# A change to a kernel

A Trainium2 kernel in Tile. Each change is traced through the code before it is run; then its result is given, and at the end why.

## The inputs

From the reference program:

~~~python
D_MODEL = 1024
BATCH = 1
SEQ = 512
DEPTH = 2
DEC_BATCH = 1
DEC_SEQ = 512
PAST_LEN = 128
N_MIXERS = 2
EXPAND = 2
D_INNER = EXPAND * D_MODEL
N_HEADS = 8
DA_HEAD_DIM = D_INNER // (2 * N_HEADS)
DA_V_DIM = 2 * DA_HEAD_DIM
DA_QK_WIDTH = 2 * N_HEADS * DA_HEAD_DIM
DA_IN = 2 * DA_QK_WIDTH + 2 * D_INNER
ROPE_THETA = 10000.0
Q_BLOCK = 128
RET_QK_DIM = D_MODEL // N_HEADS
RET_V_DIM = D_INNER // N_HEADS
RET_QK_WIDTH = N_HEADS * RET_QK_DIM
RET_IN = 2 * RET_QK_WIDTH + 2 * D_INNER
RET_CHUNK = 128
RET_ROT_BASE = 10000.0
N_ATTN_LAYERS = (DEPTH + 1) // 2
N_RET_LAYERS = DEPTH // 2
NORM_EPS = 1e-6
SUBLN_EPS = 1e-5
kernel_name = "diffattn_retnet_bidir_encoder"
_drawn_inputs = setup_inputs
def setup_inputs(seed: int = 0) -> dict:
    key = jax.random.key(seed)
    ks = jax.random.split(key, 16)
    f32 = jnp.float32
    base_decay = jnp.log(-jnp.log1p(-(2.0 ** (-5.0 - jnp.arange(N_HEADS, dtype=f32)))))
    return {
        "x_prompt": jax.random.normal(ks[0], (BATCH, SEQ, D_MODEL), f32),
        "x_sample": jax.random.normal(ks[1], (DEC_BATCH, DEC_SEQ, D_MODEL), f32),
        "norm_g": 1.0 + 0.02 * jax.random.normal(ks[2], (DEPTH, D_MODEL), f32),
        "da_w_in": jax.random.normal(ks[3], (N_ATTN_LAYERS, D_MODEL, DA_IN), f32) * D_MODEL ** -0.5,
        "da_lambda_q1": 0.1 * jax.random.normal(ks[4], (N_ATTN_LAYERS, DA_HEAD_DIM), f32),
        "da_lambda_k1": 0.1 * jax.random.normal(ks[5], (N_ATTN_LAYERS, DA_HEAD_DIM), f32),
        "da_lambda_q2": 0.1 * jax.random.normal(ks[6], (N_ATTN_LAYERS, DA_HEAD_DIM), f32),
        "da_lambda_k2": 0.1 * jax.random.normal(ks[7], (N_ATTN_LAYERS, DA_HEAD_DIM), f32),
        "da_subln_g": 1.0 + 0.02 * jax.random.normal(ks[8], (N_ATTN_LAYERS, DA_V_DIM), f32),
        "da_w_out": jax.random.normal(ks[9], (N_ATTN_LAYERS, D_INNER, D_MODEL), f32) * D_INNER ** -0.5,
        "ret_w_in": jax.random.normal(ks[10], (N_RET_LAYERS, D_MODEL, RET_IN), f32) * D_MODEL ** -0.5,
        "ret_decay_fwd": base_decay[None] + 0.1 * jax.random.normal(ks[11], (N_RET_LAYERS, N_HEADS), f32),
        "ret_decay_bwd": base_decay[None] + 0.1 * jax.random.normal(ks[12], (N_RET_LAYERS, N_HEADS), f32),
        "ret_subln_g": 1.0 + 0.02 * jax.random.normal(ks[13], (N_RET_LAYERS, RET_V_DIM), f32),
        "ret_w_out": jax.random.normal(ks[14], (N_RET_LAYERS, D_INNER, D_MODEL), f32) * D_INNER ** -0.5,
        "final_norm_g": 1.0 + 0.02 * jax.random.normal(ks[15], (D_MODEL,), f32),
    }
def setup_inputs(seed=0):
    import zlib
    import numpy as np
    out = dict(_drawn_inputs(seed))
    spreads = {}
    factors = {'da_lambda_q1': 6.61, 'da_subln_g': 5.263, 'ret_subln_g': 5.626, 'final_norm_g': 2.862}
    for name, (base, spread) in spreads.items():
        noise = np.random.default_rng([zlib.crc32(name.encode()), seed]).standard_normal(out[name].shape)
        drawn = base * np.exp(spread * noise) if base else spread * noise
        out[name] = __import__('jax').numpy.asarray(drawn.astype(out[name].dtype))
    for name, factor in factors.items():
        out[name] = (out[name] * factor).astype(out[name].dtype)
    return out
~~~

## The kernel

This version passes the check below.

~~~python
import math
from contextlib import ExitStack
import concourse.bass as bass
import concourse.tile as tile
from concourse import mybir
from concourse._compat import with_exitstack
F32 = mybir.dt.float32
F32R = mybir.dt.float32r
AF = mybir.ActivationFunctionType
ALU = mybir.AluOpType
AX = mybir.AxisListType
P = 128
S = 512
D = 1024
KT = D // P
NT = S // P
NH = 8
NG = 2
DI = 2048
SC = P ** -0.5
EPS = 1e-6
SUB_EPS = 1e-5
LAMBDA_INIT = 0.8 - 0.6 * math.exp(-0.3 * 0)
PASSES = ((0, 0), (0, 1), (1, 0))
@with_exitstack
def trunk_kernel(
    ctx: ExitStack,
    tc: tile.TileContext,
    x_prompt, x_sample, norm_g, da_w_in, lq1, lk1, lq2, lk2, da_subln_g, da_w_out,
    ret_w_in, decay_fwd, decay_bwd, ret_subln_g, ret_w_out, final_norm_g,
    rope_tab, rot_tab, ident_in, dist_in,
    y_prompt, y_sample,
):
    nc = tc.nc
    xs = (x_prompt, x_sample)
    ys = (y_prompt, y_sample)
    cp = ctx.enter_context(tc.tile_pool(name="cp", bufs=1))
    wk = ctx.enter_context(tc.tile_pool(name="wk", bufs=2))
    pj = ctx.enter_context(tc.tile_pool(name="pj", bufs=4, space=bass.MemoryType.PSUM))
    sc = ctx.enter_context(tc.tile_pool(name="sc", bufs=1, space=bass.MemoryType.PSUM))
    cnt = [0]
    def nm(s):
        cnt[0] += 1
        return f"{s}_{cnt[0]}"
    def raw_t(shape):
        return wk.tile(shape, F32, tag="raw", name=nm("raw"), bufs=3)
    def ws_t(shape):
        return wk.tile(shape, F32R, tag="ws", name=nm("ws"), bufs=4)
    def pj_t():
        return pj.tile([P, S], F32, tag="pj", name=nm("pj"))
    def tmp_t(dt=F32):
        return wk.tile([P, S], F32, tag="sw", name=nm("sw"), bufs=1)
    def col(n=1, tag="c", bufs=2):
        return wk.tile([P, n], F32, tag=tag, name=nm(tag), bufs=bufs)
    ident = cp.tile([P, P], F32, tag="ident", name="ident")
    nc.sync.dma_start(ident, ident_in)
    xnat = []
    for g in range(NG):
        for t in range(NT):
            xt = cp.tile([P, D], F32, tag=f"qk{4 * g + t}", name=nm("xnat"))
            nc.sync.dma_start(xt, xs[g][0, t * P:(t + 1) * P, :])
            xnat.append(xt)
    rows = wk.tile([P, P], F32, tag="on", name="rows")
    nc.scalar.dma_start(rows[0:16, :], norm_g.rearrange("l (k p) -> (l k) p", p=P))
    nc.scalar.dma_start(rows[16:18, :], da_subln_g.rearrange("l (k p) -> (l k) p", p=P))
    nc.scalar.dma_start(rows[18:20, :], ret_subln_g.rearrange("l (k p) -> (l k) p", p=P))
    cos = cp.tile([P, S], F32, tag="cos", name="cos1")
    sin = cp.tile([P, S], F32, tag="sin", name="sin1")
    nc.scalar.dma_start(cos, rope_tab[0])
    nc.scalar.dma_start(sin, rope_tab[1])
    lv = wk.tile([P, 4, P], F32, tag="sw", name="lv", bufs=1)
    for i, l in enumerate((lq1, lk1, lq2, lk2)):
        nc.scalar.dma_start(lv[:, i, :], l[0:1, :].partition_broadcast(P))
    dec = cp.tile([P, 2, NH], F32, tag="dec", name="dec")
    nc.scalar.dma_start(dec[:, 0, :], decay_fwd[0:1, :].partition_broadcast(P))
    nc.scalar.dma_start(dec[:, 1, :], decay_bwd[0:1, :].partition_broadcast(P))
    ones = cp.tile([P, P], F32, tag="ones", name="ones")
    nc.vector.memset(ones, 1.0)
    mhalf = cp.tile([P, NT], F32, tag="mhalf", name="mhalf")
    nc.vector.memset(mhalf, -0.5)
    gps = pj_t()
    nc.tensor.transpose(gps[:, 0:20], rows[0:20, :], ident[0:20, 0:20])
    gcol = cp.tile([P, 20], F32, tag="gcol", name="gcol")
    nc.vector.tensor_copy(gcol[:, 0:16], gps[:, 0:16])
    nc.vector.tensor_scalar(gcol[:, 16:18], gps[:, 16:18], 0.5 * (1.0 - LAMBDA_INIT), None, op0=ALU.mult)
    nc.vector.tensor_scalar(gcol[:, 18:20], gps[:, 18:20], 0.5, None, op0=ALU.mult)
    xT = [cp.tile([P, KT, S], F32, tag=f"xT{g}", name=f"xT{g}") for g in range(NG)]
    def make_h(g, layer, rstd):
        hT = cp.tile([P, 2, KT, S], F32R, tag=f"hT{g}", name=nm(f"hT{g}"))
        R = pj_t()
        for t in range(NT):
            dg = wk.tile([P, P], F32, tag="on", name=nm("dg"), bufs=2)
            nc.vector.tensor_scalar(dg, ident, rstd[:, t:t + 1], None, op0=ALU.mult)
            nc.tensor.matmul(R[:, t * P:(t + 1) * P], ones, dg, start=True, stop=True)
        for k in range(KT):
            if k % 2 == 0:
                hh = cp.tile([P, 2, S], F32, tag=f"p{k // 2 % 2}", name=nm("h"))
            h = hh[:, k % 2, :]
            nc.vector.scalar_tensor_tensor(
                h, xT[g][:, k, :], gcol[:, layer * KT + k:layer * KT + k + 1], R,
                op0=ALU.mult, op1=ALU.mult)
            nc.scalar.copy(hT[:, 0, k, :], h)
            eng = nc.gpsimd if k % 2 == 0 else nc.vector
            eng.tensor_tensor(hT[:, 1, k, :], h, hT[:, 0, k, :].bitcast(F32), op=ALU.subtract)
        return hT
    def junk(n):
        return wk.tile([P, n], F32, tag="th", name=nm("junk"), bufs=1)
    def rstd_of(ss, n, eps, bufs=2):
        m = col(n, tag=f"ms{n}", bufs=bufs)
        nc.vector.tensor_scalar(m, ss, 1.0 / D, eps, op0=ALU.mult, op1=ALU.add)
        r = col(n, tag=f"rstd{n}", bufs=bufs)
        nc.gpsimd.tensor_tensor(r, m, mhalf[:, 0:n], op=ALU.pow)
        return r
    def sumsq_nat(src2, t, ss2):
        for i in range(2):
            nc.scalar.activation(junk(S), src2[i], AF.Square, accum_out=ss2[:, i, t:t + 1])
    hT = []
    for g in range(NG):
        ss2 = wk.tile([P, 2, NT], F32, tag="ss2", name=nm("ss2"))
        for t in range(NT):
            xt = xnat[4 * g + t]
            sumsq_nat([xt[:, 0:S], xt[:, S:D]], t, ss2)
        for k in range(KT):
            ps = pj_t()
            for t in range(NT):
                nc.tensor.transpose(ps[:, t * P:(t + 1) * P], xnat[4 * g + t][:, k * P:(k + 1) * P], ident)
            nc.vector.tensor_copy(xT[g][:, k, :], ps)
        ss = col(NT, tag="ss")
        nc.vector.tensor_tensor(ss, ss2[:, 0, :], ss2[:, 1, :], op=ALU.add)
        hT.append(make_h(g, 0, rstd_of(ss, NT, EPS)))
    lp = wk.tile([P, 2, P], F32, tag="on", name="lp", bufs=2)
    nc.vector.tensor_tensor(lp[:, 0, :], lv[:, 0, :], lv[:, 1, :], op=ALU.mult)
    nc.vector.tensor_tensor(lp[:, 1, :], lv[:, 2, :], lv[:, 3, :], op=ALU.mult)
    ls = cp.tile([P, 2], F32, tag="ls", name="ls")
    nc.vector.tensor_reduce(ls, lp, op=ALU.add, axis=AX.X)
    nc.scalar.activation(ls, ls, AF.Exp)
    neglam = cp.tile([P, 1], F32, tag="neglam", name="neglam")
    nc.vector.tensor_tensor(neglam, ls[:, 1:2], ls[:, 0:1], op=ALU.subtract)
    nc.vector.tensor_scalar(neglam, neglam, -LAMBDA_INIT, None, op0=ALU.add)
    lr = cp.tile([P, 2, NH], F32, tag="lr", name="lr")
    nc.scalar.activation(lr, dec, AF.Exp)
    nc.vector.tensor_scalar(lr[:, 0, :], lr[:, 0, :], -1.0, None, op0=ALU.mult)
    def load_cols(w, c0, deint=False):
        out = []
        for half in range(2):
            r = raw_t([P, 4, P])
            nc.sync.dma_start(
                r, w[half * 512:(half + 1) * 512, c0:c0 + P].rearrange("(k p) c -> p k c", p=P))
            s = ws_t([P, 2, 4, P])
            if deint:
                rv = r.rearrange("p k (i two) -> p k two i", two=2)
                hv = s[:, 0].rearrange("p k (two i) -> p k two i", two=2)
                lo = s[:, 1].rearrange("p k (two i) -> p k two i", two=2)
            else:
                rv, hv, lo = r, s[:, 0], s[:, 1]
            nc.scalar.copy(hv, rv)
            nc.gpsimd.tensor_tensor(lo, rv, hv.bitcast(F32), op=ALU.subtract)
            out.append(s)
        return out
    def proj_steps(w, c0, evac, deint=False, piece=6):
        ws = load_cols(w, c0, deint)
        n = 0
        for g in range(NG):
            ps = pj_t()
            for k in range(KT):
                for i, (a, b) in enumerate(PASSES):
                    nc.tensor.matmul(
                        ps, ws[k // 4][:, a, k % 4, :], hT[g][:, b, k, :],
                        start=(k == 0 and i == 0), stop=(k == KT - 1 and i == 2))
                    n += 1
                    if k == KT - 1 and i == 2:
                        evac(g, ps)
                    if n % piece == 0:
                        yield
    def proj_T(w, c0, evac, deint=False):
        for _ in proj_steps(w, c0, evac, deint):
            pass
    def rope(dst, ps):
        t2 = wk.tile([P, S], F32, tag="sw", name=nm("t2"), bufs=1)
        t1 = wk.tile([P, S], F32, tag="t1", name=nm("t1"), bufs=1)
        nc.vector.tensor_tensor(t2[0:64, :], ps[64:128, :], sin[64:128, :], op=ALU.mult)
        nc.vector.tensor_tensor(t2[64:128, :], ps[0:64, :], sin[0:64, :], op=ALU.mult)
        nc.vector.tensor_tensor(t1, ps, cos, op=ALU.mult)
        nc.gpsimd.tensor_tensor(t1, t1, t2, op=ALU.add)
        nc.scalar.copy(dst[:, 0, :], t1)
        nc.gpsimd.tensor_tensor(dst[:, 1, :], t1, dst[:, 0, :].bitcast(F32), op=ALU.subtract)
    def proj_v(w, c0):
        vt = [wk.tile([P, 2, NT, 256], F32R, tag=f"v{g}", name=nm("v"), bufs=1) for g in range(NG)]
        pss = [[pj_t() for _ in range(2)] for _ in range(NG)]
        for q in range(4):
            r = raw_t([P, 2, 256])
            nc.sync.dma_start(
                r, w[q * 256:(q + 1) * 256, c0:c0 + 256].rearrange("(k p) c -> p k c", p=P))
            s = ws_t([P, 2, 2, 256])
            nc.scalar.copy(s[:, 0], r)
            nc.gpsimd.tensor_tensor(s[:, 1], r, s[:, 0].bitcast(F32), op=ALU.subtract)
            for kl in range(2):
                k = 2 * q + kl
                for g in range(NG):
                    for t in range(NT):
                        ps = pss[g][t // 2]
                        for i, (a, b) in enumerate(PASSES):
                            nc.tensor.matmul(
                                ps[:, (t % 2) * 256:(t % 2) * 256 + 256],
                                hT[g][:, b, k, t * P:(t + 1) * P], s[:, a, kl, :],
                                start=(k == 0 and i == 0 and t % 2 == 0),
                                stop=(k == KT - 1 and i == 2), skip_group_check=True)
        for g in range(NG):
            for u in range(2):
                ps = pss[g][u].rearrange("p (t e) -> p t e", t=2)
                nc.scalar.copy(vt[g][:, 0, 2 * u:2 * u + 2, :], ps)
                nc.vector.tensor_tensor(
                    vt[g][:, 1, 2 * u:2 * u + 2, :], ps,
                    vt[g][:, 0, 2 * u:2 * u + 2, :].bitcast(F32), op=ALU.subtract)
        return vt
    def new_sg():
        return [wk.tile([P, 2, S], F32, tag=f"sg{g}", name=nm("sg"), bufs=1) for g in range(NG)]
    def gate_steps(w, c0, e, sg):
        def ev(g, ps):
            th = junk(S)
            nc.scalar.activation(th, ps, AF.Tanh, scale=0.5)
            nc.vector.scalar_tensor_tensor(
                sg[g][:, e, :], th, 1.0, ps, op0=ALU.add, op1=ALU.mult)
        return proj_steps(w, c0 + e * P, ev)
    def run(gen):
        for _ in gen:
            pass
    def step(gen, n=1):
        for _ in range(n):
            next(gen, None)
    def norm_o(o, scale_col):
        ss = col(tag="css")
        if scale_col is None:
            nc.scalar.activation(junk(256), o, AF.Square, accum_out=ss)
        else:
            nc.scalar.activation(junk(256), o, AF.Square, scale=scale_col, accum_out=ss)
        rs = col(tag="crs")
        nc.gpsimd.tensor_scalar(ss, ss, 256 * SUB_EPS, None, op0=ALU.add)
        nc.gpsimd.tensor_tensor(rs, ss, mhalf[:, 0:1], op=ALU.pow)
        rr = col(tag="crr")
        if scale_col is None:
            nc.vector.tensor_scalar(rr, rs, 16.0, None, op0=ALU.mult)
        else:
            nc.vector.tensor_scalar(rr, rs, scale_col, 16.0, op0=ALU.mult, op1=ALU.mult)
        on = wk.tile([P, 256], F32, tag="on", name=nm("on"), bufs=2)
        nc.scalar.activation(on, o, AF.Copy, scale=rr)
        return on
    def gate_o(on, sg, oT, t):
        tp = sc.tile([P, S], F32, tag="tp", name=nm("tpo"))
        for e in range(2):
            nc.tensor.transpose(tp[:, e * P:(e + 1) * P], on[:, e * P:(e + 1) * P], ident)
        og = wk.tile([P, 2, P], F32, tag="og", name=nm("og"), bufs=1)
        nc.vector.tensor_tensor(
            og, tp[:, 0:256].rearrange("p (e q) -> p e q", e=2), sg[:, :, t * P:(t + 1) * P], op=ALU.mult)
        hi = oT[:, 0, :, t * P:(t + 1) * P]
        nc.scalar.copy(hi, og)
        nc.gpsimd.tensor_tensor(oT[:, 1, :, t * P:(t + 1) * P], og, hi.bitcast(F32), op=ALU.subtract)
    def new_oT():
        return [wk.tile([P, 2, 2, S], F32R, tag=f"oT{g}", name=nm("oT"), bufs=1) for g in range(NG)]
    def out_proj(w, h, gc, oT, after=None):
        ws = []
        def weights(q):
            r = raw_t([P, 2, 256])
            nc.sync.dma_start(
                r, w[h * 256:(h + 1) * 256, q * 256:(q + 1) * 256].rearrange("(e p) c -> p e c", p=P))
            s = ws_t([P, 2, 2, 256])
            for e in range(2):
                g1 = gcol[:, gc + e:gc + e + 1]
                nc.scalar.activation(s[:, 0, e, :], r[:, e, :], AF.Copy, scale=g1)
                nc.vector.scalar_tensor_tensor(
                    s[:, 1, e, :], r[:, e, :], g1, s[:, 0, e, :].bitcast(F32),
                    op0=ALU.mult, op1=ALU.subtract)
            ws.append(s)
        def unit(q, m, g):
            dm = 2 * q + m
            ps = pj_t()
            n = 0
            for e in range(2):
                for a, b in PASSES:
                    nc.tensor.matmul(ps, ws[q][:, a, e, m * P:(m + 1) * P], oT[g][:, b, e, :],
                                     start=(n == 0), stop=(n == 5))
                    n += 1
            nc.vector.tensor_tensor(xT[g][:, dm, :], ps, xT[g][:, dm, :], op=ALU.add)
        if after is None:
            for q in range(4):
                weights(q)
                for m in range(2):
                    for g in range(NG):
                        unit(q, m, g)
            return
        for q in range(4):
            weights(q)
        for g in range(NG):
            ssp = sc.tile([P, 8], F32, tag="o", name=nm("ssp"))
            for q in range(4):
                for m in range(2):
                    unit(q, m, g)
                    sum_sq(g, 2 * q + m, ssp)
            after(g, ssp)
    def sum_sq(g, dm, ssp):
        sq = wk.tile([P, S], F32, tag=("sw", "t1")[dm % 2], name=nm("sq"), bufs=1)
        nc.scalar.activation(sq, xT[g][:, dm, :], AF.Square)
        for t in range(NT):
            nc.tensor.matmul(ssp[:, 2 * t:2 * t + 2], sq[:, t * P:(t + 1) * P], ones[:, 0:2],
                             start=(dm == 0 and t == 0), stop=(dm == KT - 1), skip_group_check=True)
    def rstd_ps(ssp):
        return rstd_of(ssp.rearrange("p (t two) -> p t two", two=2)[:, :, 0], NT, EPS)
    def qk_t(i):
        return cp.tile([P, 2, S], F32R, tag=f"qk{i}", name=nm("qk"))
    w1 = da_w_in[0]
    wo1 = da_w_out[0]
    def qk_steps(h, c, qk):
        j, which = c // 2, c % 2
        def ev(g, ps):
            d = qk_t(4 * g + 2 * j + which)
            qk[g, j, which] = d
            rope(d, ps)
        return proj_steps(w1, which * DI + (2 * h + j) * P, ev)
    qk_next = {}
    run(qk_steps(0, 0, qk_next))
    for h in range(NH):
        qk, qk_next = qk_next, {}
        for c in range(1, 4):
            run(qk_steps(h, c, qk))
        vt = proj_v(w1, 2 * DI + h * 256)
        sg = new_sg()
        run(gate_steps(w1, 3 * DI + h * 256, 0, sg))
        fill = gate_steps(w1, 3 * DI + h * 256, 1, sg)
        oT = new_oT()
        tiles = [(g, t) for g in range(NG) for t in range(NT)]
        st = [{} for _ in tiles]
        def stage_a(i):
            g, t = tiles[i]
            p = cp.tile([P, 2, S], F32, tag=f"p{i % 2}", name=nm("p"))
            sm = col(2, tag="sm")
            for j in range(2):
                s = sc.tile([P, S], F32, tag="sc", name=nm("sc"), bufs=2)
                for n, (a, b) in enumerate(PASSES):
                    nc.tensor.matmul(
                        s, qk[g, j, 0][:, a, t * P:(t + 1) * P], qk[g, j, 1][:, b, :],
                        start=(n == 0), stop=(n == 2))
                nm2 = col(tag="nm")
                nc.vector.tensor_reduce(nm2, s, op=ALU.max, axis=AX.X, negate=True)
                nb = col(tag="nb")
                nc.vector.tensor_scalar(nb, nm2, SC, None, op0=ALU.mult)
                nc.scalar.activation(p[:, j, :], s, AF.Exp, scale=SC, bias=nb, accum_out=sm[:, j:j + 1])
            rc = col(2, tag="rc", bufs=4)
            nc.vector.reciprocal(rc, sm)
            cc = col(tag="cc")
            nc.vector.tensor_scalar(cc, sm[:, 0:1], rc[:, 1:2], neglam, op0=ALU.mult, op1=ALU.mult)
            nc.vector.scalar_tensor_tensor(p[:, 0, :], p[:, 1, :], cc, p[:, 0, :],
                                           op0=ALU.mult, op1=ALU.add)
            st[i].update(p=p, rc=rc)
        def stage_t(i):
            p = st[i]['p']
            tp = sc.tile([P, S], F32, tag="tp", name=nm("tpa"))
            for j in range(NT):
                nc.tensor.transpose(tp[:, j * P:(j + 1) * P], p[:, 0, j * P:(j + 1) * P], ident)
            aT = cp.tile([P, 2, S], F32R, tag=f"aT{i % 2}", name=nm("aT"))
            nc.scalar.copy(aT[:, 0, :], tp)
            nc.vector.tensor_tensor(aT[:, 1, :], tp, aT[:, 0, :].bitcast(F32), op=ALU.subtract)
            st[i]['aT'] = aT
        def stage_b(i):
            g, t = tiles[i]
            aT = st[i]['aT']
            o = sc.tile([P, 256], F32, tag="o", name=nm("o"))
            n = 0
            for a, b in PASSES:
                for j in range(NT):
                    nc.tensor.matmul(o, aT[:, a, j * P:(j + 1) * P], vt[g][:, b, j, :],
                                     start=(n == 0), stop=(n == 11))
                    n += 1
            st[i]['on'] = norm_o(o, st[i]['rc'][:, 0:1])
        def stage_c(i):
            g, t = tiles[i]
            gate_o(st[i]['on'], sg[g], oT[g], t)
        N = len(tiles)
        fill2 = qk_steps(h + 1, 0, qk_next) if h + 1 < NH else iter(())
        for i in range(N + 2):
            if i < N:
                stage_a(i)
            step(fill)
            if i >= N - 1:
                step(fill2, 3)
            if 0 <= i - 1 < N:
                stage_t(i - 1)
            if 0 <= i - 2:
                if i == 2:
                    step(fill, 1)
                stage_c(i - 2)
            if 0 <= i - 1 < N:
                stage_b(i - 1)
        run(fill)
        run(fill2)
        if h < NH - 1:
            out_proj(wo1, h, 16, oT)
        else:
            hT2 = []
            out_proj(wo1, h, 16, oT, lambda g, ssp: hT2.append(make_h(g, 1, rstd_ps(ssp))))
            hT = hT2
    w2 = ret_w_in[0]
    wo2 = ret_w_out[0]
    cos = cp.tile([P, S], F32, tag="cos", name="cos2")
    sin = cp.tile([P, S], F32, tag="sin", name="sin2")
    nc.sync.dma_start(cos, rot_tab[0])
    nc.sync.dma_start(sin, rot_tab[1])
    def ret_qk_steps(h, which, qk):
        def ev(g, ps):
            d = qk_t(2 * g + which)
            qk[g, which] = d
            rope(d, ps)
        return proj_steps(w2, which * D + h * P, ev, deint=True)
    fg = None
    def finish(g, ssp):
        rstd = rstd_ps(ssp)
        for t in range(NT):
            y = cp.tile([P, D], F32, tag=f"qk{4 * g + t}", name=nm("y"))
            for i in range(2):
                ps = pj_t()
                for k in range(4):
                    nc.tensor.transpose(
                        ps[:, k * P:(k + 1) * P], xT[g][:, 4 * i + k, t * P:(t + 1) * P], ident)
                nc.vector.scalar_tensor_tensor(
                    y[:, i * S:(i + 1) * S], ps, rstd[:, t:t + 1], fg[:, i * S:(i + 1) * S],
                    op0=ALU.mult, op1=ALU.mult)
            nc.sync.dma_start(ys[g][0, t * P:(t + 1) * P, :], y)
    qk_next = {}
    run(ret_qk_steps(0, 0, qk_next))
    for h in range(NH):
        qk, qk_next = qk_next, {}
        run(ret_qk_steps(h, 1, qk))
        Fd = cp.tile([P, 896], F32, tag="p0", name=nm("F"))
        nc.sync.dma_start(Fd, dist_in)
        mid = wk.tile([P, P], F32, tag="og", name=nm("mid"), bufs=1)
        mid2 = wk.tile([P, P], F32, tag="on", name=nm("mid2"), bufs=2)
        nc.vector.tensor_scalar(mid, Fd[:, 384:512], 0.0, lr[:, 0, h:h + 1], op0=ALU.max, op1=ALU.mult)
        nc.vector.tensor_scalar(mid2, Fd[:, 384:512], 0.0, lr[:, 1, h:h + 1], op0=ALU.min, op1=ALU.mult)
        nc.vector.tensor_tensor(mid, mid, mid2, op=ALU.add)
        nc.scalar.activation(Fd[:, 0:384], Fd[:, 0:384], AF.Exp, scale=lr[:, 1, h:h + 1])
        nc.scalar.activation(Fd[:, 512:896], Fd[:, 512:896], AF.Exp, scale=lr[:, 0, h:h + 1])
        nc.scalar.activation(Fd[:, 384:512], mid, AF.Exp)
        vt = proj_v(w2, 2 * D + h * 256)
        sg = new_sg()
        oT = new_oT()
        fill = [gate_steps(w2, 2 * D + DI + h * 256, e, sg) for e in range(2)]
        aTs = {}
        for g in range(NG):
            for j in range(NT):
                s = sc.tile([P, S], F32, tag="sc", name=nm("s2"), bufs=2)
                for i, (a, b) in enumerate(PASSES):
                    nc.tensor.matmul(s, qk[g, 1][:, a, j * P:(j + 1) * P], qk[g, 0][:, b, :],
                                     start=(i == 0), stop=(i == 2))
                t1 = wk.tile([P, S], F32, tag="t1", name=nm("rt"), bufs=1)
                nc.vector.scalar_tensor_tensor(
                    t1, s, SC, Fd[:, 384 - P * j:896 - P * j], op0=ALU.mult, op1=ALU.mult)
                tag = f"qk{4 + j}" if g == 0 else ("p1", "aT0", "aT1", "qk1")[j]
                aT = cp.tile([P, 2, S], F32R, tag=tag, name=nm("aTr"))
                nc.scalar.copy(aT[:, 0, :], t1)
                nc.vector.tensor_tensor(aT[:, 1, :], t1, aT[:, 0, :].bitcast(F32), op=ALU.subtract)
                aTs[g, j] = aT
                step(fill[g], 2)
        for f in fill:
            run(f)
        fill2 = ret_qk_steps(h + 1, 0, qk_next) if h + 1 < NH else iter(())
        tiles = [(g, t) for g in range(NG) for t in range(NT)]
        ons = {}
        for i in range(len(tiles) + 2):
            if i < len(tiles):
                g, t = tiles[i]
                if i % 2 == 0:
                    o = sc.tile([P, 256], F32, tag="o", name=nm("o"))
                else:
                    o = sc.tile([P, 256], F32, tag="sc", name=nm("o"), bufs=2)
                n = 0
                for a, b in PASSES:
                    for j in range(NT):
                        nc.tensor.matmul(o, aTs[g, j][:, a, t * P:(t + 1) * P], vt[g][:, b, j, :],
                                         start=(n == 0), stop=(n == 11))
                        n += 1
                ons[i] = norm_o(o, None)
            step(fill2)
            if i >= 2:
                g, t = tiles[i - 2]
                gate_o(ons[i - 2], sg[g], oT[g], t)
        run(fill2)
        if h < NH - 1:
            out_proj(wo2, h, 18, oT)
        else:
            fg = cp.tile([P, D], F32, tag="p0", name="fg")
            nc.sync.dma_start(fg, final_norm_g.rearrange("(a d) -> a d", a=1).partition_broadcast(P))
            out_proj(wo2, h, 18, oT, finish)
_INS = ['x_prompt', 'x_sample', 'norm_g', 'da_w_in', 'da_lambda_q1', 'da_lambda_k1', 'da_lambda_q2',
        'da_lambda_k2', 'da_subln_g', 'da_w_out', 'ret_w_in', 'ret_decay_fwd', 'ret_decay_bwd',
        'ret_subln_g', 'ret_w_out', 'final_norm_g']
_OUTS = [((1, S, D), 'float32'), ((1, S, D), 'float32')]
def _tables():
    import numpy as np
    pos = np.arange(S, dtype=np.float32)[:, None]
    def tab(inv):
        ang = (pos * inv[None, :].astype(np.float32)).astype(np.float32).astype(np.float64)
        c = np.cos(ang).astype(np.float32).T
        s = np.sin(ang).astype(np.float32).T
        return np.ascontiguousarray(np.stack([np.concatenate([c, c]), np.concatenate([s, -s])]))
    half = P // 2
    inv1 = (10000.0 ** (-np.arange(0, P, 2, dtype=np.float64) / P)).astype(np.float32)
    lin = (np.arange(half, dtype=np.float32) / np.float32(half - 1)).astype(np.float64)
    inv2 = np.float32(1.0) / (10000.0 ** lin).astype(np.float32)
    dist = np.arange(896, dtype=np.float32)[None, :] - 384.0 - np.arange(P, dtype=np.float32)[:, None]
    return [("rope", tab(inv1)), ("rot", tab(inv2)), ("ident", np.eye(P, dtype=np.float32)),
            ("dist", np.ascontiguousarray(dist.astype(np.float32)))]
def kernel(**inputs):
    import numpy as _np
    import concourse.bacc as _bacc
    import concourse.tile as _tile
    from concourse import mybir as _mybir
    from concourse.bass_utils import run_bass_kernel_spmd as _run
    nc = _bacc.Bacc("TRN2", target_bir_lowering=False, num_devices=1, dynamic_dma_scratch_size=1024)
    arrays, args = {}, []
    named = [(n, _np.ascontiguousarray(_np.asarray(inputs[n]))) for n in _INS] + _tables()
    for name, a in named:
        arrays[f"in_{name}_dram"] = a
        args.append(nc.dram_tensor(f"in_{name}_dram", a.shape, _mybir.dt.from_np(a.dtype), kind="ExternalInput").ap())
    for i, (shape, dtype) in enumerate(_OUTS):
        dt = _mybir.dt.from_np(_np.dtype(dtype))
        args.append(nc.dram_tensor(f"out_{i}_dram", shape, dt, kind="ExternalOutput").ap())
    with _tile.TileContext(nc) as tc:
        trunk_kernel(tc, *args)
    r = _run(nc, [arrays], core_ids=[0])
    got = tuple(r.results[0][f"out_{i}_dram"] for i in range(len(_OUTS)))
    return got
~~~

## The check

Each version is built for the chip and then run in the instruction-level simulator with its race detector on. The run must end, and the outputs must be finite and agree with the reference within bounds. A version can fail by a data race, a semaphore race, a deadlock, NaN or inf, wrong values, a read of memory that it has not written, or a refusal by the build. The simulator fills memory that was never written with NaN and refuses most reads of bytes that still belong to an earlier tile. Tile gives a tile its slot at its first write; tiles of one tag take their slots in the order in which the code first writes them, while other ready work may be reordered; a deadlock over slots is found when the kernel is built.

## Change 1, to the kernel above

~~~diff
--- before.py
+++ after.py
@@ -54,12 +54,6 @@
         return wk.tile([P, n], F32, tag=tag, name=nm(tag), bufs=bufs)
     ident = cp.tile([P, P], F32, tag="ident", name="ident")
     nc.sync.dma_start(ident, ident_in)
-    xnat = []
-    for g in range(NG):
-        for t in range(NT):
-            xt = cp.tile([P, D], F32, tag=f"qk{4 * g + t}", name=nm("xnat"))
-            nc.sync.dma_start(xt, xs[g][0, t * P:(t + 1) * P, :])
-            xnat.append(xt)
     rows = wk.tile([P, P], F32, tag="on", name="rows")
     nc.scalar.dma_start(rows[0:16, :], norm_g.rearrange("l (k p) -> (l k) p", p=P))
     nc.scalar.dma_start(rows[16:18, :], da_subln_g.rearrange("l (k p) -> (l k) p", p=P))
@@ -85,13 +79,12 @@
     nc.vector.tensor_scalar(gcol[:, 16:18], gps[:, 16:18], 0.5 * (1.0 - LAMBDA_INIT), None, op0=ALU.mult)
     nc.vector.tensor_scalar(gcol[:, 18:20], gps[:, 18:20], 0.5, None, op0=ALU.mult)
     xT = [cp.tile([P, KT, S], F32, tag=f"xT{g}", name=f"xT{g}") for g in range(NG)]
-    def make_h(g, layer, rstd):
+    def bcast_col(R, t, c):
+        dg = wk.tile([P, P], F32, tag="on", name=nm("dg"), bufs=2)
+        nc.vector.tensor_scalar(dg, ident, c, None, op0=ALU.mult)
+        nc.tensor.matmul(R[:, t * P:(t + 1) * P], ones, dg, start=True, stop=True)
+    def make_h(g, layer, R):
         hT = cp.tile([P, 2, KT, S], F32R, tag=f"hT{g}", name=nm(f"hT{g}"))
-        R = pj_t()
-        for t in range(NT):
-            dg = wk.tile([P, P], F32, tag="on", name=nm("dg"), bufs=2)
-            nc.vector.tensor_scalar(dg, ident, rstd[:, t:t + 1], None, op0=ALU.mult)
-            nc.tensor.matmul(R[:, t * P:(t + 1) * P], ones, dg, start=True, stop=True)
         for k in range(KT):
             if k % 2 == 0:
                 hh = cp.tile([P, 2, S], F32, tag=f"p{k // 2 % 2}", name=nm("h"))
@@ -105,41 +98,33 @@
         return hT
     def junk(n):
         return wk.tile([P, n], F32, tag="th", name=nm("junk"), bufs=1)
-    def rstd_of(ss, n, eps, bufs=2):
-        m = col(n, tag=f"ms{n}", bufs=bufs)
+    def rstd_of(ss, n, eps):
+        m = col(n, tag=f"ms{n}")
         nc.vector.tensor_scalar(m, ss, 1.0 / D, eps, op0=ALU.mult, op1=ALU.add)
-        r = col(n, tag=f"rstd{n}", bufs=bufs)
+        r = col(n, tag=f"rstd{n}")
         nc.gpsimd.tensor_tensor(r, m, mhalf[:, 0:n], op=ALU.pow)
         return r
-    def sumsq_nat(src2, t, ss2):
-        for i in range(2):
-            nc.scalar.activation(junk(S), src2[i], AF.Square, accum_out=ss2[:, i, t:t + 1])
-    hT = []
-    for g in range(NG):
-        ss2 = wk.tile([P, 2, NT], F32, tag="ss2", name=nm("ss2"))
+    def load_x(g):
+        out = []
         for t in range(NT):
-            xt = xnat[4 * g + t]
-            sumsq_nat([xt[:, 0:S], xt[:, S:D]], t, ss2)
-        for k in range(KT):
-            ps = pj_t()
-            for t in range(NT):
-                nc.tensor.transpose(ps[:, t * P:(t + 1) * P], xnat[4 * g + t][:, k * P:(k + 1) * P], ident)
-            nc.vector.tensor_copy(xT[g][:, k, :], ps)
-        ss = col(NT, tag="ss")
-        nc.vector.tensor_tensor(ss, ss2[:, 0, :], ss2[:, 1, :], op=ALU.add)
-        hT.append(make_h(g, 0, rstd_of(ss, NT, EPS)))
-    lp = wk.tile([P, 2, P], F32, tag="on", name="lp", bufs=2)
-    nc.vector.tensor_tensor(lp[:, 0, :], lv[:, 0, :], lv[:, 1, :], op=ALU.mult)
-    nc.vector.tensor_tensor(lp[:, 1, :], lv[:, 2, :], lv[:, 3, :], op=ALU.mult)
-    ls = cp.tile([P, 2], F32, tag="ls", name="ls")
-    nc.vector.tensor_reduce(ls, lp, op=ALU.add, axis=AX.X)
-    nc.scalar.activation(ls, ls, AF.Exp)
-    neglam = cp.tile([P, 1], F32, tag="neglam", name="neglam")
-    nc.vector.tensor_tensor(neglam, ls[:, 1:2], ls[:, 0:1], op=ALU.subtract)
-    nc.vector.tensor_scalar(neglam, neglam, -LAMBDA_INIT, None, op0=ALU.add)
-    lr = cp.tile([P, 2, NH], F32, tag="lr", name="lr")
-    nc.scalar.activation(lr, dec, AF.Exp)
-    nc.vector.tensor_scalar(lr[:, 0, :], lr[:, 0, :], -1.0, None, op0=ALU.mult)
+            xt = cp.tile([P, D], F32, tag=f"qk{4 * g + t}", name=nm("xnat"))
+            nc.sync.dma_start(xt, xs[g][0, t * P:(t + 1) * P, :])
+            out.append(xt)
+        return out
+    def first_h(g, xnat):
+        R = sc.tile([P, S], F32, tag="sc", name=nm("R"), bufs=2)
+        for t in range(NT):
+            xt = xnat[t]
+            ss = col(1, tag="ssf")
+            jk = cp.tile([P, D], F32, tag="aT0", name=nm("jk"))
+            nc.scalar.activation(jk, xt, AF.Square, accum_out=ss)
+            for i in range(2):
+                ps = sc.tile([P, 4, P], F32, tag=("tp", "o")[i], name=nm("xtp"))
+                for k in range(4):
+                    nc.tensor.transpose(ps[:, k, :], xt[:, (4 * i + k) * P:(4 * i + k + 1) * P], ident)
+                nc.vector.tensor_copy(xT[g][:, 4 * i:4 * i + 4, t * P:(t + 1) * P], ps)
+            bcast_col(R, t, rstd_of(ss, 1, EPS))
+        return make_h(g, 0, R)
     def load_cols(w, c0, deint=False):
         out = []
         for half in range(2):
@@ -157,8 +142,8 @@
             nc.gpsimd.tensor_tensor(lo, rv, hv.bitcast(F32), op=ALU.subtract)
             out.append(s)
         return out
-    def proj_steps(w, c0, evac, deint=False, piece=6):
-        ws = load_cols(w, c0, deint)
+    def proj_steps(w, c0, evac, deint=False, piece=6, ws=None):
+        ws = ws or load_cols(w, c0, deint)
         n = 0
         for g in range(NG):
             ps = pj_t()
@@ -257,67 +242,78 @@
         nc.gpsimd.tensor_tensor(oT[:, 1, :, t * P:(t + 1) * P], og, hi.bitcast(F32), op=ALU.subtract)
     def new_oT():
         return [wk.tile([P, 2, 2, S], F32R, tag=f"oT{g}", name=nm("oT"), bufs=1) for g in range(NG)]
-    def out_proj(w, h, gc, oT, after=None):
-        ws = []
-        def weights(q):
-            r = raw_t([P, 2, 256])
-            nc.sync.dma_start(
-                r, w[h * 256:(h + 1) * 256, q * 256:(q + 1) * 256].rearrange("(e p) c -> p e c", p=P))
-            s = ws_t([P, 2, 2, 256])
-            for e in range(2):
-                g1 = gcol[:, gc + e:gc + e + 1]
-                nc.scalar.activation(s[:, 0, e, :], r[:, e, :], AF.Copy, scale=g1)
-                nc.vector.scalar_tensor_tensor(
-                    s[:, 1, e, :], r[:, e, :], g1, s[:, 0, e, :].bitcast(F32),
-                    op0=ALU.mult, op1=ALU.subtract)
-            ws.append(s)
-        def unit(q, m, g):
-            dm = 2 * q + m
-            ps = pj_t()
-            n = 0
-            for e in range(2):
-                for a, b in PASSES:
-                    nc.tensor.matmul(ps, ws[q][:, a, e, m * P:(m + 1) * P], oT[g][:, b, e, :],
-                                     start=(n == 0), stop=(n == 5))
-                    n += 1
-            nc.vector.tensor_tensor(xT[g][:, dm, :], ps, xT[g][:, dm, :], op=ALU.add)
-        if after is None:
-            for q in range(4):
-                weights(q)
-                for m in range(2):
-                    for g in range(NG):
-                        unit(q, m, g)
-            return
+    def out_weights(w, h, gc, q):
+        r = raw_t([P, 2, 256])
+        nc.sync.dma_start(
+            r, w[h * 256:(h + 1) * 256, q * 256:(q + 1) * 256].rearrange("(e p) c -> p e c", p=P))
+        s = ws_t([P, 2, 2, 256])
+        for e in range(2):
+            g1 = gcol[:, gc + e:gc + e + 1]
+            nc.scalar.activation(s[:, 0, e, :], r[:, e, :], AF.Copy, scale=g1)
+            nc.vector.scalar_tensor_tensor(
+                s[:, 1, e, :], r[:, e, :], g1, s[:, 0, e, :].bitcast(F32),
+                op0=ALU.mult, op1=ALU.subtract)
+        return s
+    def out_unit(s, q, m, g, oT):
+        dm = 2 * q + m
+        ps = pj_t()
+        n = 0
+        for e in range(2):
+            for a, b in PASSES:
+                nc.tensor.matmul(ps, s[:, a, e, m * P:(m + 1) * P], oT[g][:, b, e, :],
+                                 start=(n == 0), stop=(n == 5))
+                n += 1
+        nc.vector.tensor_tensor(xT[g][:, dm, :], ps, xT[g][:, dm, :], op=ALU.add)
+    def out_proj(w, h, gc, oT):
         for q in range(4):
-            weights(q)
-        for g in range(NG):
-            ssp = sc.tile([P, 8], F32, tag="o", name=nm("ssp"))
-            for q in range(4):
-                for m in range(2):
-                    unit(q, m, g)
-                    sum_sq(g, 2 * q + m, ssp)
-            after(g, ssp)
+            s = out_weights(w, h, gc, q)
+            for m in range(2):
+                for g in range(NG):
+                    out_unit(s, q, m, g, oT)
+    def last_out_steps(ws, g, oT, after):
+        ssp = pj_t()
+        for q in range(4):
+            for m in range(2):
+                out_unit(ws[q], q, m, g, oT)
+                sum_sq(g, 2 * q + m, ssp)
+                yield
+        ss = ssp[:, 0:2 * NT].rearrange("p (t two) -> p t two", two=2)[:, :, 0]
+        after(g, rstd_of(ss, NT, EPS))
     def sum_sq(g, dm, ssp):
         sq = wk.tile([P, S], F32, tag=("sw", "t1")[dm % 2], name=nm("sq"), bufs=1)
         nc.scalar.activation(sq, xT[g][:, dm, :], AF.Square)
         for t in range(NT):
             nc.tensor.matmul(ssp[:, 2 * t:2 * t + 2], sq[:, t * P:(t + 1) * P], ones[:, 0:2],
                              start=(dm == 0 and t == 0), stop=(dm == KT - 1), skip_group_check=True)
-    def rstd_ps(ssp):
-        return rstd_of(ssp.rearrange("p (t two) -> p t two", two=2)[:, :, 0], NT, EPS)
     def qk_t(i):
         return cp.tile([P, 2, S], F32R, tag=f"qk{i}", name=nm("qk"))
     w1 = da_w_in[0]
     wo1 = da_w_out[0]
-    def qk_steps(h, c, qk):
+    def qk_steps(h, c, qk, ws=None):
         j, which = c // 2, c % 2
         def ev(g, ps):
             d = qk_t(4 * g + 2 * j + which)
             qk[g, j, which] = d
             rope(d, ps)
-        return proj_steps(w1, which * DI + (2 * h + j) * P, ev)
+        return proj_steps(w1, which * DI + (2 * h + j) * P, ev, ws=ws)
+    xnat0 = load_x(0)
+    ws0 = load_cols(w1, 0)
+    xnat1 = load_x(1)
+    hT = [first_h(0, xnat0), first_h(1, xnat1)]
     qk_next = {}
-    run(qk_steps(0, 0, qk_next))
+    run(qk_steps(0, 0, qk_next, ws0))
+    lp = wk.tile([P, 2, P], F32, tag="on", name="lp", bufs=2)
+    nc.vector.tensor_tensor(lp[:, 0, :], lv[:, 0, :], lv[:, 1, :], op=ALU.mult)
+    nc.vector.tensor_tensor(lp[:, 1, :], lv[:, 2, :], lv[:, 3, :], op=ALU.mult)
+    ls = cp.tile([P, 2], F32, tag="ls", name="ls")
+    nc.vector.tensor_reduce(ls, lp, op=ALU.add, axis=AX.X)
+    nc.scalar.activation(ls, ls, AF.Exp)
+    neglam = cp.tile([P, 1], F32, tag="neglam", name="neglam")
+    nc.vector.tensor_tensor(neglam, ls[:, 1:2], ls[:, 0:1], op=ALU.subtract)
+    nc.vector.tensor_scalar(neglam, neglam, -LAMBDA_INIT, None, op0=ALU.add)
+    lr = cp.tile([P, 2, NH], F32, tag="lr", name="lr")
+    nc.scalar.activation(lr, dec, AF.Exp)
+    nc.vector.tensor_scalar(lr[:, 0, :], lr[:, 0, :], -1.0, None, op0=ALU.mult)
     for h in range(NH):
         qk, qk_next = qk_next, {}
         for c in range(1, 4):
@@ -375,7 +371,18 @@
             g, t = tiles[i]
             gate_o(st[i]['on'], sg[g], oT[g], t)
         N = len(tiles)
-        fill2 = qk_steps(h + 1, 0, qk_next) if h + 1 < NH else iter(())
+        last = h == NH - 1
+        if last:
+            wso = [out_weights(wo1, h, 16, q) for q in range(4)]
+            hT2 = []
+            def after(g, rstd):
+                R = sc.tile([P, S], F32, tag="sc", name=nm("R"), bufs=2)
+                for t in range(NT):
+                    bcast_col(R, t, rstd[:, t:t + 1])
+                hT2.append(make_h(g, 1, R))
+            fill2 = last_out_steps(wso, 0, oT, after)
+        else:
+            fill2 = qk_steps(h + 1, 0, qk_next)
         for i in range(N + 2):
             if i < N:
                 stage_a(i)
@@ -392,12 +399,11 @@
                 stage_b(i - 1)
         run(fill)
         run(fill2)
-        if h < NH - 1:
+        if last:
+            run(last_out_steps(wso, 1, oT, after))
+            hT = hT2
+        else:
             out_proj(wo1, h, 16, oT)
-        else:
-            hT2 = []
-            out_proj(wo1, h, 16, oT, lambda g, ssp: hT2.append(make_h(g, 1, rstd_ps(ssp))))
-            hT = hT2
     w2 = ret_w_in[0]
     wo2 = ret_w_out[0]
     cos = cp.tile([P, S], F32, tag="cos", name="cos2")
@@ -411,8 +417,7 @@
             rope(d, ps)
         return proj_steps(w2, which * D + h * P, ev, deint=True)
     fg = None
-    def finish(g, ssp):
-        rstd = rstd_ps(ssp)
+    def finish(g, rstd):
         for t in range(NT):
             y = cp.tile([P, D], F32, tag=f"qk{4 * g + t}", name=nm("y"))
             for i in range(2):
@@ -461,7 +466,14 @@
                 step(fill[g], 2)
         for f in fill:
             run(f)
-        fill2 = ret_qk_steps(h + 1, 0, qk_next) if h + 1 < NH else iter(())
+        last = h == NH - 1
+        if last:
+            fg = cp.tile([P, D], F32, tag="p0", name="fg")
+            nc.sync.dma_start(fg, final_norm_g.rearrange("(a d) -> a d", a=1).partition_broadcast(P))
+            wso = [out_weights(wo2, h, 18, q) for q in range(4)]
+            fill2 = last_out_steps(wso, 0, oT, finish)
+        else:
+            fill2 = ret_qk_steps(h + 1, 0, qk_next)
         tiles = [(g, t) for g in range(NG) for t in range(NT)]
         ons = {}
         for i in range(len(tiles) + 2):
@@ -478,17 +490,16 @@
                                          start=(n == 0), stop=(n == 11))
                         n += 1
                 ons[i] = norm_o(o, None)
-            step(fill2)
+            if i >= 6:
+                step(fill2, 2)
             if i >= 2:
                 g, t = tiles[i - 2]
                 gate_o(ons[i - 2], sg[g], oT[g], t)
         run(fill2)
-        if h < NH - 1:
+        if last:
+            run(last_out_steps(wso, 1, oT, finish))
+        else:
             out_proj(wo2, h, 18, oT)
-        else:
-            fg = cp.tile([P, D], F32, tag="p0", name="fg")
-            nc.sync.dma_start(fg, final_norm_g.rearrange("(a d) -> a d", a=1).partition_broadcast(P))
-            out_proj(wo2, h, 18, oT, finish)
 _INS = ['x_prompt', 'x_sample', 'norm_g', 'da_w_in', 'da_lambda_q1', 'da_lambda_k1', 'da_lambda_q2',
         'da_lambda_k2', 'da_subln_g', 'da_w_out', 'ret_w_in', 'ret_decay_fwd', 'ret_decay_bwd',
         'ret_subln_g', 'ret_w_out', 'final_norm_g']
~~~

### Trace

**1. Hunks, in order.**
- The up-front `xnat` loads go; they return in `load_x(g)`, tags `qk0..7`.
- `make_h` now takes a ready `R`, and `bcast_col` fills it through tag `on`.
- `rstd_of` loses its `bufs` argument.
- `first_h` is new. It uses `R` in PSUM tag `sc`, `ps` in `tp` or `o`, `jk` in `aT0`, and columns `ssf`, `ms1` and `rstd1`.
- `proj_steps` gains `ws=None`.
- `out_proj` is split into `out_weights` (tags `raw`, `ws`), `out_unit`, and the generator `last_out_steps`, with `ssp` now in `pj`.
- `ws0` is loaded early, and the `lp`/`neglam`/`lr` block moves after `run(qk_steps(0, 0, qk_next, ws0))`.
- Attention, last head: `wso` (four `ws` tiles) is made before the tile loop, and `fill2` becomes `last_out_steps`.
- Retention, last head: `fg` and `wso` are made after the fills, with `step(fill2, 2)` from i = 6.

**2. PSUM space and shapes.** `pj` has 4 banks, `sc` 2, `tp` 1 and `o` 1, eight in all. The new `ps` `[P,4,P]` F32 is 2048 bytes, one bank. `o` tiles were 1024 bytes padded to a bank, so the count stays at eight. `jk` is 4096 bytes, equal to `aT` `[P,2,S]`. `ssf`, `ms1` and `rstd1` add a few bytes per partition.

**3. `first_h` values.** For t = 0, `nc.scalar.activation(jk, xt, AF.Square, accum_out=ss)` sums all 1024 columns, replacing two halves and an add. Transposes for i = 0 cover chunks 0..3 and for i = 1 chunks 4..7. They are copied to `xT[g][:, 4*i:4*i+4, t*P:(t+1)*P]`, with matching shapes `[P,4,P]`. At t = 3 the columns are 384..511. All of `xT` is written before `make_h` reads it. Each `bcast_col` matmul has `start=True` on disjoint columns and never accumulates, so clearing the bank's bits loses no data. The VectorE copies read one PSUM operand. `make_h` reads `R` as its only PSUM operand. This part is sound.

**4. Early `ws0`.** Two `ws` tiles of four are held until projection 0. No other `ws` tile is needed in between. `ws or load_cols` receives a non-empty list and keeps it. The tiles `qk0` and `qk4` follow `xnat` in their tags, whose readers precede them and do not need them.

**5. Moved `lp` block against tag `sw`.** `lv` lives in `sw`, `bufs=1`, and its readers (`lp`) are now written after `rope`, whose `t2` also wants `sw`. Does that close a cycle? The `lp` operations need only `lv` and an `on` slot. The earlier `on` tiles are the `dg` tiles, which the ones-matmuls release without `rope`. Nothing in `lp` depends on `t2`, so ready work can go ahead of the blocked `t2`. Whether the scheduler passes the blocked instruction on VectorE rests on that allowed reordering. It is a risk, not a proven cycle. `neglam` and `lr` are still written before their first readers, `stage_a` and the retention decays.

**6. Attention, last head, tag `ws`.** `ws_t` has `bufs=4`. In order:
- `run(gate_steps(w1, 3 * DI + h * 256, 0, sg))` finishes and its two `ws` tiles have all their readers.
- `fill = gate_steps(w1, 3 * DI + h * 256, 1, sg)` calls `proj_steps`, which contains `yield`. Its first line, `ws = ws or load_cols(w, c0, deint)`, therefore runs only at the first `next`. No tile is made here.
- `wso = [out_weights(wo1, h, 16, q) for q in range(4)]` first writes four `ws` tiles, which take all four slots.
- At i = 0, after `stage_a(0)`, `step(fill)` runs `load_cols`, whose two `ws` tiles are the fifth and sixth in tag order.

**7. Can any `wso` slot be freed before that fill?** The readers of `wso[0]` outside `out_weights` are the matmuls in `out_unit(ws[q], q, m, g, oT)`, for g = 0 inside `fill2` (from i = 7) and for g = 1 in `run(last_out_steps(wso, 1, oT, after))`, after the loop. The slot is released only when all of them are done. The g = 1 readers need `oT[1]`, written by `gate_o`, which multiplies by `sg[:, :, t * P:(t + 1) * P]`. The middle index spans e = 0 and e = 1. The e = 1 half comes from `fill`'s `ev`, whose `ps` comes from matmuls on `fill`'s `ws` tiles. The chain is:

fill's `ws` write → needs a `wso` slot → needs the `out_unit` matmuls → need `oT` → need `sg[g][:, 1, :]` → needs fill's matmuls → need fill's `ws` write.

Every link is a data or slot dependency, so reordering on any engine does not break it. The g = 0 readers alone close the same cycle through `oT[0]`. `wso[1..3]` have the same readers, so no other slot comes free.

**8. Could the fill come first in the tag instead?** Tiles of one tag are first written in code order, and `wso` stands ahead of the first `step(fill)`. The previous code called `weights(q)` four times only after `run(fill)`, when those readers needed nothing further from `ws`. The change loses exactly that ordering.

**9. Timing of the interleave, apart from the slots.** Fill steps at i = 0, 1, 2 plus the extra one give four, which is 24 matmuls and the g = 0 evacuation before `stage_c(0)`. The next four end at i = 6, before `stage_c(4)`. `fill2` starts at i = 7, after `stage_c(0..3)` wrote `oT[0]`. Its ninth step, at i = 9, calls `after`. `hT0` was last read by `fill`, already traced. `dg` takes `on` slots while `on` of tile 7 awaits `stage_c(7)`, but the first `dg` can reuse the other slot repeatedly. No wrong value appears here.

**10. Retention, last head.** `for f in fill: run(f)` comes before `wso`, so both gates are finished with `ws`. `fg` in `p0` follows the last reads of `Fd`. Steps at i = 6..9 give eight units, and `oT[0]` is complete after `gate_o` at i = 5. `run(fill2)` then calls `finish`. `ssp` holds one `pj` slot and three remain. No cycle arises here.

**11. Weighing.** The arithmetic, shapes and PSUM count hold. The `sw` ordering of step 5 is possible trouble of the same kind. The `ws` cycle of steps 6 and 7 is certain on every schedule and is met while slots are assigned, before any simulation. The forecast is a deadlock over slots, found at build.

Verdict before the run: it deadlocks (chance of passing: 3 in 100).

### Result

The version deadlocked.

~~~text
DeadlockException: Deadlock detected!
Tile ws_2033_10362 (needed by I-10363, InstTensorCopy from kernel.py::141) is waiting for a slot of tag 'ws' of pool 'wk' (bufs=4); all of that tag's slots are held by ws_2015_10309, ws_2017_10316, ws_2019_10323, ws_2021_10330.
Tile raw_2250_11232 (needed by I-11233, InstDMACopy from kernel.py::132) is waiting for a slot of tag 'raw' of pool 'wk' (bufs=3); all of that tag's slots are held by raw_2032_10360, raw_2034_10365, raw_2248_11227.
Tile tpa_2087_10549 (needed by I-10550, InstMatmult from kernel.py::354) is waiting for a slot of tag 'tp' of pool 'sc' (bufs=1); all of that tag's slots are held by tpo_2068_10487.
Tile p_2097_10587 (needed by I-10597, InstActivation from kernel.py::342) is waiting for a slot of tag 'p0' of pool 'cp' (bufs=1); all of that tag's slots are held by p_2055_10439.
Tile sc_2119_10658 (needed by I-10659, InstMatmult from kernel.py::335) is waiting for a slot of tag 'sc' of pool 'sc' (bufs=2); all of that tag's slots are held by sc_2099_10589, sc_2102_10598.
If the tiles on a line above must be live at the same time, raise bufs= for their tag or give some of them another tag.
  line 537, in kernel: with _tile.TileContext(nc) as tc:
~~~

## Trying a fix

Steps 6 to 8 found it. The waiting ws_2033_10362 is the late fill's tile; the holders ws_2015_10309, ws_2017_10316, ws_2019_10323 and ws_2021_10330 are the four `wso` tiles. Those must be first written after the fill's, hence at i = N - 1, just before `fill2` starts.

~~~diff
--- before.py
+++ after.py
@@ -374,5 +374,5 @@
         last = h == NH - 1
         if last:
-            wso = [out_weights(wo1, h, 16, q) for q in range(4)]
+            wso = []
             hT2 = []
             def after(g, rstd):
@@ -388,4 +388,6 @@
                 stage_a(i)
             step(fill)
+            if last and i == N - 1:
+                wso.extend([out_weights(wo1, h, 16, q) for q in range(4)])
             if i >= N - 1:
                 step(fill2, 3)
~~~

The fill's eight pieces end at i = 6, so its `ws` tiles are released by matmuls that need nothing from `wso`. `fill2` holds the same list, filled before its first step at i = 7. The four weights fit the four slots, and later `raw` and `ws` tiles follow them. The remaining risk is a fault in `first_h`, the moved `lp` block or the last retention head, none of them simulated yet; each reads as sound. Chance of passing: 88 in 100.

The patched version passed the check.

The run confirms that first-writing the `wso` tiles after the fill's pieces ends the deadlock, and the numbers pass the check; the patched version was not run on a chip. The patch cures the fault. It gives up making the last attention head's output weights before the tile loop: they now come at i = 7. The "hence" of the try is stricter than the order asks: any place after the first `step(fill)` puts `wso` behind the fill's tiles, and only i = 7 was run. Handing the fill early tiles through `ws=`, which `gate_steps` would have to pass on, ahead of `wso`, is another place to mend, not run.

## Why change 1 failed

The deciding rule is that tiles of one tag are first written in code order, and it is stated with the check; that `ws` has four slots is in the code. A generator's body runs only from its first `next`, so the fill's `ws` tiles take their place in that order there, not where the generator is made. Before the change, `out_proj` wrote its weights only after `run(fill)`, and that protected the lines.

On a chip. The build stops while the instructions are being ordered, so no program exists and nothing reaches a chip.

The trace in hindsight. Steps 6 and 7 decided it. Step 7 has one false claim: "`wso[1..3]` have the same readers". Outside `out_weights`, `wso[q]` is read only by the units of its own q, two values of m for each g; all of them need `oT`, so the chain stands. Step 5 names only the `dg` tiles as the earlier `on` tiles; `rows` is one too, and its transpose, which needs no `rope`, releases it. Step 5 left the `sw` order of `lv` and `t2` open. The patched version keeps that order and passes, which settles it for this build. Step 10 found no cycle in the retention part; the patched version leaves that part as the change wrote it, with `wso` made before its loop, and passes.

To carry over. When weight loads are hoisted ahead of a loop that steps a generator, place the generator's own first write in the same tag's order, since its body starts only at the first `next`. Then count whether the hoisted tiles leave the generator the slots that it needs at once, if their readers depend on that generator's output.
